# A change to a kernel

A Trainium2 kernel in raw Bass. Each change is traced through the code before it is run; then its result is given, and at the end why.

## The inputs

From the reference program:

~~~python
D_MODEL = 2048
BATCH = 1
SEQ = 512
DEPTH = 1
HEAD_DIM = 64
N_Q_HEADS = 16
N_KV_HEADS = 4
Q_PER_KV = N_Q_HEADS // N_KV_HEADS
ATTN_WIDTH = N_Q_HEADS * HEAD_DIM
KV_WIDTH = N_KV_HEADS * HEAD_DIM
WINDOW = 128
BLOCK = 128
ROPE_THETA = 500000.0
ROT_DIM = HEAD_DIM // 4
CONV_WIDTH = D_MODEL // 2
CONV_K = 3
N_MEM = 256
X_HEADS = 4
X_HEAD_DIM = 128
X_WIDTH = X_HEADS * X_HEAD_DIM
D_FF = -(-8 * D_MODEL // (3 * 256)) * 256
IN_SIZES = (ATTN_WIDTH, KV_WIDTH, KV_WIDTH, CONV_WIDTH, CONV_WIDTH, CONV_WIDTH, D_MODEL, D_MODEL)
IN_WIDTH = sum(IN_SIZES)
EPS = 1e-6
kernel_name = "hybrid_swa_sink_shortconv_gated_merge"
_drawn_inputs = setup_inputs
def setup_inputs(seed: int = 0) -> dict:
    key = jax.random.key(seed)
    ks = jax.random.split(key, 20)
    f32 = jnp.float32
    def nrm(k, shape, scale):
        return jax.random.normal(k, shape, f32) * scale
    L, D = DEPTH, D_MODEL
    return {
        "x": nrm(ks[0], (BATCH, SEQ, D), 1.0),
        "mem": nrm(ks[1], (BATCH, N_MEM, D), 1.0),
        "g_mix": 1.0 + nrm(ks[2], (L, D), 0.02),
        "w_in": nrm(ks[3], (L, D, IN_WIDTH), D ** -0.5),
        "conv_w": nrm(ks[4], (L, CONV_K, CONV_WIDTH), CONV_K ** -0.5),
        "sinks": nrm(ks[5], (L, N_Q_HEADS), 0.5),
        "w_attn_o": nrm(ks[6], (L, ATTN_WIDTH, D), ATTN_WIDTH ** -0.5),
        "w_conv_o": nrm(ks[7], (L, CONV_WIDTH, D), CONV_WIDTH ** -0.5),
        "w_out": nrm(ks[8], (L, D, D), D ** -0.5),
        "g_xattn": 1.0 + nrm(ks[9], (L, D), 0.02),
        "g_mem": 1.0 + nrm(ks[10], (L, D), 0.02),
        "w_xq": nrm(ks[11], (L, D, X_WIDTH), D ** -0.5),
        "w_xkv": nrm(ks[12], (L, D, 2 * X_WIDTH), D ** -0.5),
        "w_xo": nrm(ks[13], (L, X_WIDTH, D), X_WIDTH ** -0.5),
        "g_ffn": 1.0 + nrm(ks[14], (L, D), 0.02),
        "w_gate_up": nrm(ks[15], (L, D, 2 * D_FF), D ** -0.5),
        "w_down": nrm(ks[16], (L, D_FF, D), D_FF ** -0.5),
        "g_final": 1.0 + nrm(ks[17], (D,), 0.02),
    }
def setup_inputs(seed=0):
    import zlib
    import numpy as np
    out = dict(_drawn_inputs(seed))
    spreads = {}
    factors = {'g_mix': 2.914,
     'sinks': 64.0,
     'g_xattn': 8.0,
     'g_mem': 8.0,
     'g_ffn': 14.119,
     'g_final': 7.987}
    for name, (base, spread) in spreads.items():
        noise = np.random.default_rng([zlib.crc32(name.encode()), seed]).standard_normal(out[name].shape)
        drawn = base * np.exp(spread * noise) if base else spread * noise
        out[name] = __import__('jax').numpy.asarray(drawn.astype(out[name].dtype))
    for name, factor in factors.items():
        out[name] = (out[name] * factor).astype(out[name].dtype)
    return out
~~~

## The kernel

This version passes the check below. Parts that the changes do not touch are left out, as marked.

~~~python
from contextlib import ExitStack
import numpy as np
import concourse.bass as bass
from concourse import mybir
F32 = mybir.dt.float32
F32R = mybir.dt.float32r
ACT = mybir.ActivationFunctionType
ALU = mybir.AluOpType
P = 128
D = 2048
SEQ = 512
NMEM = 256
KT = D // P
TT = SEQ // P
MT = NMEM // P
# ... lines 16 to 25 left out
XH = 4
XHD = 128
# ... lines 28 to 40 left out
B_MERGE = B_CONV + 6 * KT
MERGE_BLOCKS = 2 * KT + 2 * CT
B_WOUT = B_MERGE + 4 * MERGE_BLOCKS
B_XQ = B_WOUT + 4 * KT
B_XK = B_XQ + KT
B_XV = B_XK + KT
B_XO = B_XV + KT
B_G0 = B_XO + 4 * XH
B_U0 = B_G0 + KT
# ... lines 50 to 54 left out
G_MERGE = 9
G_WOUT = G_MERGE + 16
G_XQ = G_WOUT + 4
G_XK = G_XQ + 1
G_XV = G_XK + 1
G_XO = G_XV + 1
G_G0 = G_XO + 4
G_U0 = G_G0 + 1
G_FFN = G_U0 + 1
G_LAST = G_FFN + 6 * (FG - 1)
RAW = 4
# ... lines 66 to 71 left out
def build(nc, x, mem, g_mix, w_in, conv_w, sinks, w_attn_o, w_conv_o, w_out, g_xattn, g_mem,
          w_xq, w_xkv, w_xo, g_ffn, w_gate_up, w_down, g_final, rope, out):
    with ExitStack() as ctx:
        def sem(name):
            return ctx.enter_context(nc.semaphore(name))
        KB = 1024
# ... lines 78 to 80 left out
        def at(name, off, shape, dt=F32):
            return nc.alloc_sbuf_tensor_at(name, shape, dt, offset=base + off)
        h_hi = at("h_hi", 0, [P, KT, SEQ], F32R)
# ... lines 84 to 91 left out
        acc = at("acc", 96 * KB, [P, KT, SEQ])
# ... lines 93 to 103 left out
        mem_t = at("mem_t", 128 * KB, [P, KT, 2, NMEM], F32R)
        xo_t = at("xo_t", 128 * KB, [P, XH, 2, SEQ], F32R)
        xq_t = at("xq_t", 160 * KB, [P, XH, SEQ])
        kx = at("kx", 168 * KB, [P, XH, NMEM])
        vx = at("vx", 172 * KB, [P, MT, XH * XHD])
        px = at("px", 176 * KB, [P, XH * TT, NMEM])
        act_t = at("act_t", 144 * KB, [P, 4, 2, SEQ], F32R)
        up = at("up", 160 * KB, [P, 4, SEQ])
# ... lines 112 to 118 stand in the diff
        mask = at("mask", o, [P, 256]); o += KB
        ident = at("ident", o, [P, P]); o += 512
        ones = at("ones", o, [P, P]); o += 512
        prow = at("prow", 192 * KB, [88, P])
# ... lines 123 to 126 left out
        rcol = at("rcol", o + 32, [P, TT])
        rtm = at("rtm", o + 64, [P, TT])
        ssm = at("ssm", o + 96, [P, MT])
        rmem = at("rmem", o + 128, [P, MT])
        rtm2 = at("rtm2", o + 160, [P, MT])
        rtp = at("rtp", o + 192, [P, TT])
# ... lines 133 to 135 left out
        st_x = at("st_x", o, [P, 4, XH * TT])
        o += 256
        gmix, gx, gm, gf = (par[:, KT * i:KT * i + KT] for i in range(4))
        assert o <= size, o
        bank = [ctx.enter_context(nc.psum_tensor(f"bank{i}", [P, 512], F32)) for i in range(8)]
        A, B = bank[0:4], bank[4:8]
        def banks(g):
            if g < G_MERGE:
                return B if g >= G_CONV or g == 1 else A
            return A if g % 2 else B
# ... lines 146 to 156 left out
        s_done = sem("bank_done")
        s_freed = sem("bank_freed")
# ... lines 159 to 164 left out
        s_rcol = sem("x_rstd_ready")
        s_rT = sem("rstd_broadcast")
        s_rbc = sem("rbc_ready")
# ... lines 168 to 182 left out
        s_mg = sem("merged_tiles")
        s_mhi = sem("merged_hi_ready")
        s_mlo = sem("merged_lo_ready")
# ... lines 186 to 191 stand in the diff
        s_mthi = sem("mem_hi_ready")
        s_mtlo = sem("mem_lo_ready")
        s_xs = sem("xscores_done")
        s_xm = sem("xmax_ready")
        s_xe = sem("xexp_done")
        s_xp = sem("xprobs_ready")
        s_xpT = sem("xprobs_transposed")
        s_xpt = sem("xprobs_t_ready")
        s_xoo = sem("xheads_done")
        s_xohi = sem("xheads_hi_ready")
        s_xolo = sem("xheads_lo_ready")
# ... lines 203 to 211 stand in the diff
        s_var = sem("variance_ready")
        s_root = sem("root_ready")
        s_v = sem("vector_step")
        block = ctx.enter_context(nc.Block())
        @block.sync
        def _(sp):
# ... lines 218 to 224 left out
            def load(n0, per, i, c, w, row, col):
                n = n0 + c
                free = 2 * (n - RAW) + 2
                if i is None:
                    if n >= RAW:
                        sp.wait_ge(s_lo, free)
                    src = w[row:row + 256, col:col + 512].rearrange("(b p) n -> p b n", p=P)
                    sp.dma_start(raw[:, n % RAW, :, :], src).then_inc(s_raw[n % RAW], 16)
                else:
                    need = sp.to_reg(i * (2 * per) + free)
                    src = w[bass.ds(row, 256), bass.ds(col, 512)].rearrange("(b p) n -> p b n", p=P)
                    sp.dma_start(raw[:, n % RAW, :, :], src).wait_op(s_lo, need, "sem-ge").then_inc(s_raw[n % RAW], 16)
# ... lines 237 to 301 left out
        def _(pe):
            def wait_block(b0, per, i, k):
                pe.wait_ge(s_lo, b0 + k + 1 + (i * per if i is not None else 0))
            def columns(bk, k, n, hi, lo, width=SEQ, wait_bank=None):
                s = k % SPL
                for j in range(4):
# ... lines 308 to 313 left out
                    mm = pe.matmul(o_, w_lo[:, s, c], hi, start=False, stop=(k == n - 1))
                    if k == n - 1:
                        mm.then_inc(s_done, 1)
                if k < n - 1:
                    mm.then_inc(s_used, 1)
            def rows(bk, k, n, hi, lo, tiles, inc, wait_bank=None):
                s = k % SPL
                for j in range(tiles):
                    if k == 0 and wait_bank:
                        wait_bank(j)
                    c = slice(j * P, (j + 1) * P)
                    pe.matmul(bk[j][:, :], hi[:, c], w_hi[:, s, :], start=(k == 0), stop=False)
                    pe.matmul(bk[j][:, :], hi[:, c], w_lo[:, s, :], start=False, stop=False)
                    mm = pe.matmul(bk[j][:, :], lo[:, c], w_hi[:, s, :], start=False, stop=(k == n - 1))
                    if k == n - 1:
                        mm.then_inc(s_done, inc)
                if k < n - 1:
# ... lines 331 to 336 stand in the diff
                if kg == 0:
                    pe.wait_ge(s_x[t], 16)
                if m >= 8:
                    pe.wait_ge(s_xlo, m - 7)
                for q in range(4):
                    k = 4 * kg + q
                    mm = pe.transpose(bank[m % 8][:, q * P:(q + 1) * P], x_nat[:, t, k * P:(k + 1) * P], ident[:, :])
                mm.then_inc(s_xT, 1)
                if m == 3:
                    pe.wait_ge(s_prow, 80)
                    pe.transpose(bank[7][:, 0:88], prow[:, :], ident[0:88, 0:88]).then_inc(s_parT, 1)
                if m == 6:
                    pe.wait_ge(s_par, 1)
            def qkv_transposes(g, t):
                pe.wait_ge(s_stage, 4 * g + t + 1)
                src = stage[:, t, :, :].rearrange("p h d -> p (h d)") if g < 2 else kdup[:, t, :, :, :].rearrange("p h a d -> p (h a d)")
                for q in range(4):
                    mm = pe.transpose(banks(g)[t][:, q * P:(q + 1) * P], src[:, q * P:(q + 1) * P], ident[:, :])
                mm.then_inc(s_tr, 1)
            for g in range(3):
                for k in range(KT):
# ... lines 358 to 360 left out
                    if g == 1 and k == 0:
                        pe.wait_ge(s_rbc, 1)
                    if g == 2 and k == 0:
# ... lines 364 to 374 stand in the diff
            def scores(u):
                p, n = divmod(u, TT)
                c0 = 0 if n else P
# ... lines 378 to 380 left out
                for e in range(2):
                    r = slice(HD * e, HD * e + HD)
                    mm = pe.matmul((S0, S1)[e][:, c0:256], q_t[r, p, n * P:(n + 1) * P],
                                   k_t[r, p // 2, (n - 1) * P + c0:(n + 1) * P], start=True, stop=True)
                mm.then_inc(s_s, 1)
            def probs_transposes(u):
# ... lines 387 to 396 left out
                mm.then_inc(s_pT, 1)
# ... lines 398 to 427 left out
            with pe.Fori(0, 4) as i:
                b, g = B_MERGE, G_MERGE
                for kind in range(4):
                    n = KT if kind % 2 == 0 else CT
                    for k in range(n):
                        wait_block(b, MERGE_BLOCKS, i, k)
                        if kind % 2 == 0:
                            hi, lo = h_hi[:, k, :], h_lo[:, k, :]
                        else:
                            if kind == 1:
                                pe.wait_ge(s_clo, k + 1)
                            src = conv_t if kind == 1 else attn_t
                            hi, lo = src[:, k, 0, :], src[:, k, 1, :]
                        columns(banks(g), k, n, hi, lo, wait_bank=freed(g, 16, i))
                    b += n
                    g += 1
            with pe.Fori(0, 2) as i:
                for c in range(2):
                    for k in range(KT):
                        wait_block(B_WOUT + KT * c, 2 * KT, i, k)
                        pe.wait_ge(s_mlo, k + 1)
                        columns(banks(G_WOUT + c), k, KT, mrg_t[:, k, 0, :], mrg_t[:, k, 1, :],
                                wait_bank=freed(G_WOUT + c, 8, i))
            for k in range(KT):
# ... lines 452 to 519 stand in the diff
                for k in range(KT):
                    wait_block(b, per_b, i, k)
# ... lines 522 to 530 stand in the diff
                        wait_block(b + 4 * c, per_b, i, k)
                        if c == 0:
                            pe.wait_ge(s_alo, alo + k + 1 + (i * 4 if i is not None else 0))
                        columns(banks(g + c), k, 4, act_t[:, k, 0, :], act_t[:, k, 1, :], wait_bank=freed(g + c, per_g, i))
            hidden(G_G0, B_G0, 0, 0, None, norm=True)
            pe.wait_ge(s_rbc, 3)
            hidden(G_U0, B_U0, 0, 0, None)
            with pe.Fori(0, FG - 1) as i:
                hidden(G_FFN, B_FFN, 24, FFN_BLOCKS, i)
                down(G_FFN + 1, B_FFN + KT, 0, 24, FFN_BLOCKS, i)
# ... lines 541 to 557 stand in the diff
                    mm = pe.transpose(bk[:, q * P:(q + 1) * P], acc[:, 4 * kg + q, t * P:(t + 1) * P], ident[:, :])
                mm.then_inc(s_fT, 1)
        @block.scalar
        def _(act):
            def hi(b0, g, k, gain=None, per=0, gper=0, i=None):
                n = (b0 + k) // 2
                s = (b0 + k) % SPL
                if k % 2 == 0:
                    act.wait_ge(s_raw[n % RAW], 16 * (n // RAW + 1) + (i * (2 * per) if i is not None else 0))
                if k == SPL - 1 and g:
                    act.wait_ge(s_done, 4 * g + (i * (4 * gper) if i is not None else 0))
                elif b0 + k >= SPL:
                    before = g if k >= SPL else g - 1
                    act.wait_ge(s_used, b0 + k - SPL + 1 - before + (i * (per - gper) if i is not None else 0))
                sc = 1.0 if gain is None else gain[:, k:k + 1]
                nc.scalar.activation(w_hi[:, s, :], raw[:, n % RAW, (b0 + k) % 2, :], ACT.Copy, scale=sc).then_inc(s_hi, 1)
            def group(b0, g, n, gain=None, per=0, gper=0, i=None, after=None):
                for k in range(n):
                    hi(b0, g, k, gain, per, gper, i)
                    if after and n > 4 and 4 <= k < 8:
                        after(k - 4)
                if after and n <= 4:
                    for j in range(4):
                        after(j)
# ... lines 582 to 590 left out
            def root(n, dst, var):
                act.wait_ge(s_var, n)
                nc.scalar.activation(dst, var, ACT.Sqrt).then_inc(s_root, 1)
# ... lines 594 to 651 left out
            def gate(g, func, gper=0, i=None):
                def f(j):
                    act.wait_ge(s_freed, 4 * g + j + 1 + (i * (4 * gper) if i is not None else 0))
                    nc.scalar.activation(tile4[:, j, :], tile4[:, j, :], func).then_inc(s_gate, 1)
                return f
            def merged_hi(k):
                if k == 0:
                    act.wait_ge(s_done, 4 * (G_MERGE + 13) + 4)
                if k == 8:
                    act.wait_ge(s_done, 4 * (G_MERGE + 15) + 4)
                if k >= 8:
                    act.wait_ge(s_mg, k + 1)
                nc.scalar.activation(mrg_t[:, k, 0, :], acc[:, k, :], ACT.Copy).then_inc(s_mhi, 1)
            M, G, MB = B_MERGE, G_MERGE, MERGE_BLOCKS
            group(M, G, KT, gmix, after=conv_hi)
            with act.Fori(0, 3) as i:
                group(M + KT, G + 1, CT, None, MB, 4, i, gate(G, ACT.Sigmoid, 4, i))
                group(M + KT + CT, G + 2, KT, gmix, MB, 4, i)
                group(M + 2 * KT + CT, G + 3, CT, None, MB, 4, i, gate(G + 2, ACT.Sigmoid, 4, i))
                group(M + MB, G + 4, KT, gmix, MB, 4, i)
            M += 3 * MB
            G += 12
            group(M + KT, G + 1, CT, after=gate(G, ACT.Sigmoid))
            act.wait_ge(s_mg, 8)
            for k in range(KT):
                hi(M + KT + CT, G + 2, k, gmix)
# ... lines 678 to 754 stand in the diff
                group(b + KT, g + 1, 4, None, per, 6, i, gate(g, ACT.Silu, 6, i))
                for c in range(1, 4):
                    group(b + KT + 4 * c, g + 1 + c, 4, None, per, 6, i)
                group(b + 2 * KT, g + 5, KT, gf, per, 6, i)
            group(B_LAST, G_LAST, 4, after=hidden_hi(4 * (FG - 1)))
# ... lines 760 to 766 stand in the diff
            for j in range(4):
                f_sq(3)(j)
            root(5, rcol[:, :], rtm[:, :])
        @block.vector
        def _(dve):
            step = [0]
            def link(ins):
                ins.then_inc(s_v, 1)
                step[0] += 1
                dve.wait_ge(s_v, step[0])
            def rsqrt(n, dst, var, tmp, total):
                nc.vector.tensor_scalar(var, total, 1.0 / D, EPS, ALU.mult, ALU.add).then_inc(s_var, 1)
                dve.wait_ge(s_root, n)
                link(nc.vector.reciprocal(dst, dst))
                link(nc.vector.tensor_tensor(tmp, dst, dst, ALU.mult))
                link(nc.vector.tensor_tensor(tmp, tmp, var, ALU.mult))
                link(nc.vector.tensor_scalar(tmp, tmp, -0.5, 1.5, ALU.mult, ALU.add))
                return nc.vector.tensor_tensor(dst, dst, tmp, ALU.mult)
            def lo(b0, per, i, k, g=None):
                n = (b0 + k) // 2
                s = (b0 + k) % SPL
                dve.wait_ge(s_hi, b0 + k + 1 + (i * per if i is not None else 0))
                src = raw[:, n % RAW, (b0 + k) % 2, :]
                if g is None:
                    nc.vector.tensor_tensor(w_lo[:, s, :], src, w_hi[:, s, :], ALU.subtract).then_inc(s_lo, 1)
                else:
                    nc.vector.scalar_tensor_tensor(w_lo[:, s, :], src, g[:, k:k + 1], w_hi[:, s, :],
                                                   ALU.mult, ALU.subtract).then_inc(s_lo, 1)
            def group(b0, n, g=None, per=0, i=None, after=None):
                for k in range(n):
                    lo(b0, per, i, k, g)
                    if after and n > 4 and 3 <= k < 7:
                        after(k - 3)
                if after and n <= 4:
                    for j in range(4):
                        after(j)
            def out_of(g, j, per=0, i=None):
                dve.wait_ge(s_freed, 4 * g + j + 1 + (i * per if i is not None else 0))
            def done(g, j, per=0, i=None):
                dve.wait_ge(s_done, 4 * g + j + 1 + (i * per if i is not None else 0))
# ... lines 807 to 872 left out
            def heads_lo(u):
                p, n = divmod(u, TT)
                dve.wait_ge(s_ohi, u + 1)
                for e in range(2):
                    r = slice(HD * e, HD * e + HD)
                    q = slice(n * P, (n + 1) * P)
                    ins = nc.vector.tensor_tensor(attn_t[r, p, 1, q], A[3][r, e * P:(e + 1) * P], attn_t[r, p, 0, q], ALU.subtract)
# ... lines 880 to 926 left out
                            conv_out(g - 1)
                        if 0 <= slot - 8 < UNITS:
                            masked(slot - 8)
# ... lines 930 to 935 stand in the diff
                def f(j):
                    done(g, j, per, i)
                    dve.wait_ge(s_gate, gates + j + 1 + (i * gper if i is not None else 0))
                    dst = acc[:, t + j, :] if i is None else acc[:, bass.ds(i * 4 + t + j, 1), :].rearrange("p a n -> p (a n)")
                    nc.vector.tensor_tensor(dst if first else tile4[:, j, :], banks(g)[j][:, :], tile4[:, j, :],
                                            ALU.mult).then_inc(s_freed, 1)
                    if not first:
                        out_of(g, j, per, i)
                        nc.vector.tensor_tensor(dst, dst, tile4[:, j, :], ALU.add).then_inc(s_mg, 1)
# ... lines 945 to 960 left out
            def merged_lo(k):
                dve.wait_ge(s_mhi, k + 1)
                nc.vector.tensor_tensor(mrg_t[:, k, 1, :], acc[:, k, :], mrg_t[:, k, 0, :], ALU.subtract).then_inc(s_mlo, 1)
            group(M + KT, CT, None, after=gate_out(G))
            for k in range(KT):
                lo(M + KT + CT, 0, None, k, gmix)
                if 3 <= k < 7:
                    branch_out(G + 1, True, 24, 12)(k - 3)
                if k >= 10:
                    merged_lo(k - 10)
# ... lines 971 to 1075 stand in the diff
                    dve.wait_ge(s_gate, gates + j + 1 + (i * 4 if i is not None else 0))
                    nc.vector.tensor_tensor(up[:, j, :], banks(g)[j][:, :], rbc[:, :], ALU.mult).then_inc(s_freed, 1)
                    out_of(g, j, per, i)
                    nc.vector.tensor_tensor(tile4[:, j, :], up[:, j, :], tile4[:, j, :], ALU.mult).then_inc(s_upp, 1)
                    dve.wait_ge(s_ahi, n0 + j + 1 + (i * 4 if i is not None else 0))
                    nc.vector.tensor_tensor(act_t[:, j, 1, :], tile4[:, j, :], act_t[:, j, 0, :], ALU.subtract).then_inc(s_alo, 1)
                return f
            def down_out(g, c, per=0, i=None):
                def f(j):
                    done(g, j, per, i)
                    t = 4 * c + j
                    nc.vector.tensor_tensor(acc[:, t, :], acc[:, t, :], banks(g)[j][:, :], ALU.add).then_inc(s_freed, 1)
                return f
            group(B_U0, KT, gf, after=gate_out(G_G0))
            with dve.Fori(0, FG - 1) as i:
                b, per = B_FFN, FFN_BLOCKS
                group(b, KT, gf, per, i, hidden_out(G_FFN - 1, 32, 0, 24, i))
                group(b + KT, 4, None, per, i, gate_out(G_FFN, 24, i))
                for c in range(1, 4):
                    group(b + KT + 4 * c, 4, None, per, i, down_out(G_FFN + c, c - 1, 24, i))
                group(b + 2 * KT, KT, gf, per, i, down_out(G_FFN + 4, 3, 24, i))
            group(B_LAST, 4, after=hidden_out(G_LAST - 1, 32 + 4 * (FG - 1), 4 * (FG - 1)))
            def last_out(g, c):
                def f(j):
# ... lines 1100 to 1120 stand in the diff
                bk = bank[(m + 1) % 8] if FB is A else bank[(m + 5) % 8]
                dve.wait_ge(s_fT, m + 1)
                f = slice(512 * kg, 512 * kg + 512)
                nc.vector.scalar_tensor_tensor(y_out[:, t, f], bk[:, :], rcol[:, t:t + 1], gfin[:, f],
# ... lines 1125 to 1142 left out
~~~

## The check

Each version is built for the chip and then run in the instruction-level simulator with its race detector on. The run must end, and the outputs must be finite and agree with the reference within bounds. A version can fail by a data race, a semaphore race, a deadlock, NaN or inf, wrong values, a read of memory that it has not written, or a refusal by the build. The simulator fills memory that was never written with NaN and refuses most reads of bytes that still belong to an earlier tile.

## Change 1, to the kernel above

~~~diff
--- before.py
+++ after.py
@@ -112,7 +112,7 @@
         gfin = at("gfin", 176 * KB, [P, D])
         y_out = at("y_out", 0, [P, TT, D])
         tile4 = at("tile4", 192 * KB, [P, 4, SEQ])
-        pt_x = at("pt_x", 192 * KB, [P, 2, MT, SEQ])
+        pt_x = at("pt_x", 96 * KB, [P, XH, MT, SEQ])
         o = 200 * KB
         rbc = at("rbc", o, [P, SEQ]); o += 2 * KB
         pt_s = at("pt_s", o, [P, 2, 2, P]); ssq = at("ssq", o, [P, SEQ]); o += 2 * KB
@@ -186,6 +186,9 @@
         s_hs = sem("h_sum_ready")
         s_hhi = sem("h_hi_ready")
         s_hlo = sem("h_lo_ready")
+        s_sqr = sem("squares_ready")
+        s_sqa = sem("squares_added")
+        s_sum = sem("squares_summed")
         s_ssm = sem("mem_squares_ready")
         s_mn = sem("mem_normalised")
         s_mT = sem("mem_transposed")
@@ -203,9 +206,6 @@
         s_upp = sem("hidden_ready")
         s_ahi = sem("hidden_hi_ready")
         s_alo = sem("hidden_lo_ready")
-        s_fsq = sem("final_squares_ready")
-        s_fs = sem("final_sum_done")
-        s_fr = sem("final_rstd_ready")
         s_fT = sem("final_transposed")
         s_y = sem("y_ready")
         s_out = sem("out_stored")
@@ -331,6 +331,17 @@
                     mm.then_inc(s_used, 1)
             def freed(g, per=0, i=None):
                 return lambda j: pe.wait_ge(s_freed, 4 * (g - 2) + j + 1 + (i * per if i is not None else 0))
+            def square_sums(bk, n):
+                pe.wait_ge(s_sqa, n)
+                for t in range(TT):
+                    mm = pe.matmul(bk[:, t:t + 1], ssq[:, t * P:(t + 1) * P], ones[:, 0:1], start=True, stop=True)
+                mm.then_inc(s_sum, 1)
+            def broadcast_rstd(bk, n):
+                pe.wait_ge(s_rcol, n)
+                for t in range(TT):
+                    mm = pe.matmul(bk[:, t * P:(t + 1) * P], rcol[:, t:t + 1].to_broadcast([P, P]), ident[:, :],
+                                   start=True, stop=True)
+                mm.then_inc(s_rT, 1)
             pe.wait_ge(s_const, 3)
             for m in range(TT * 4):
                 t, kg = divmod(m, 4)
@@ -364,11 +375,7 @@
                         pe.wait_ge(s_qkv, 4)
                     rows(banks(g), k, KT, h_hi[:, k, :], h_lo[:, k, :], TT, 1)
                     if g == 0 and k == 13:
-                        pe.wait_ge(s_rcol, 1)
-                        for t in range(TT):
-                            mm = pe.matmul(B[0][:, t * P:(t + 1) * P], rcol[:, t:t + 1].to_broadcast([P, P]), ident[:, :],
-                                           start=True, stop=True)
-                        mm.then_inc(s_rT, 1)
+                        broadcast_rstd(B[0], 1)
                     if g and 6 <= k < 10:
                         qkv_transposes(g - 1, k - 6)
             S0, S1, PT, O = A
@@ -452,68 +459,69 @@
                 wait_block(B_XQ, 0, None, k)
                 pe.wait_ge(s_hlo, k + 1)
                 columns(banks(G_XQ), k, KT, h_hi[:, k, :], h_lo[:, k, :], wait_bank=freed(G_XQ))
-                if k == 8:
-                    pe.wait_ge(s_hs, 2 * KT)
-                    pe.matmul(B[0][:, :], ones[:, :], ssq[:, :], start=True, stop=True).then_inc(s_rT, 1)
-                    pe.wait_ge(s_mn, MT)
-                if 9 <= k < 13:
-                    for m in range(2 * (k - 9), 2 * (k - 9) + 2):
-                        t, kg = divmod(m, 4)
+                if k == 9:
+                    square_sums(B[0], KT)
+                if k == 12:
+                    broadcast_rstd(B[0], 2)
+                if 10 <= k < 14:
+                    for m in range(2 * (k - 10), 2 * (k - 10) + 2):
+                        kg, t = divmod(m, MT)
                         if m == 0:
-                            pe.wait_ge(s_rbc, 2)
-                        if m >= 4:
-                            pe.wait_ge(s_mtlo, m - 3)
+                            pe.wait_ge(s_mn, MT)
+                        if m >= 3:
+                            pe.wait_ge(s_mtlo, m - 2)
                         for q in range(4):
-                            mm = pe.transpose(B[m % 4][:, q * P:(q + 1) * P],
+                            mm = pe.transpose(B[1 + m % 3][:, q * P:(q + 1) * P],
                                               mem_n[:, t, (4 * kg + q) * P:(4 * kg + q + 1) * P], ident[:, :])
                         mm.then_inc(s_mT, 1)
             for k in range(KT):
                 wait_block(B_XK, 0, None, k)
                 if k == 0:
                     pe.wait_ge(s_mtlo, 8)
+                    pe.wait_ge(s_rbc, 2)
                 columns(banks(G_XK), k, KT, mem_t[:, k, 0, :], mem_t[:, k, 1, :], width=NMEM)
-            XU = XH * TT
-            for k in range(KT):
-                wait_block(B_XV, 0, None, k)
-                rows(banks(G_XV), k, KT, mem_t[:, k, 0, :], mem_t[:, k, 1, :], MT, 2, wait_bank=freed(G_XV))
-                h, t = divmod(k, TT)
-                if k == 0:
+            def x_scores(u):
+                h, t = divmod(u, TT)
+                if u == 0:
                     pe.wait_ge(s_freed, 4 * G_XK + 4)
-                if k >= 2:
-                    pe.wait_ge(s_xe, k - 1)
-                pe.matmul(B[k % 2][:, 0:NMEM], xq_t[:, h, t * P:(t + 1) * P], kx[:, h, :],
+                if u >= 4:
+                    pe.wait_ge(s_xe, u - 3)
+                pe.matmul(B[u % 4][:, 0:NMEM], xq_t[:, h, t * P:(t + 1) * P], kx[:, h, :],
                           start=True, stop=True).then_inc(s_xs, 1)
             def x_transposes(h):
                 for c in range(MT):
                     if h:
                         pe.wait_ge(s_xpt, 2 * (h - 1) + c + 1)
+                    else:
+                        pe.wait_ge(s_freed, 4 * G_XQ + 3 + c)
                     for t in range(TT):
                         pe.wait_ge(s_xp, TT * h + t + 1)
-                        mm = pe.transpose(B[2 + c][:, t * P:(t + 1) * P], px[:, TT * h + t, c * P:(c + 1) * P], ident[:, :])
+                        mm = pe.transpose(A[2 + c][:, t * P:(t + 1) * P], px[:, TT * h + t, c * P:(c + 1) * P], ident[:, :])
                     mm.then_inc(s_xpT, 1)
-            def x_heads(h):
+            for k in range(KT):
+                wait_block(B_XV, 0, None, k)
+                rows(banks(G_XV), k, KT, mem_t[:, k, 0, :], mem_t[:, k, 1, :], MT, 2, wait_bank=freed(G_XV))
+                if 1 <= k < 9:
+                    x_scores(2 * (k - 1))
+                    x_scores(2 * (k - 1) + 1)
+                if 5 <= k < 12 and k % 2:
+                    x_transposes((k - 5) // 2)
+            for h in range(XH):
                 if h == 0:
                     pe.wait_ge(s_freed, 4 * G_XV + 4)
                 pe.wait_ge(s_xpt, 2 * h + 2)
-                if h >= 2:
-                    pe.wait_ge(s_xolo, h - 1)
                 for c in range(MT):
-                    mm = pe.matmul(A[2 + h % 2][:, :], vx[:, c, h * XHD:(h + 1) * XHD], pt_x[:, h % 2, c, :],
+                    mm = pe.matmul(B[h][:, :], vx[:, c, h * XHD:(h + 1) * XHD], pt_x[:, h, c, :],
                                    start=(c == 0), stop=(c == MT - 1))
                 mm.then_inc(s_xoo, 1)
-            x_transposes(0)
-            for h in range(1, XH):
-                x_transposes(h)
-                x_heads(h - 1)
-            x_heads(XH - 1)
             for c in range(4):
                 for k in range(XH):
                     wait_block(B_XO + XH * c, 0, None, k)
                     pe.wait_ge(s_xolo, k + 1)
                     def wb(j):
-                        if c < 2:
-                            pe.wait_ge(s_xolo, XH)
-                        if c:
+                        if c == 0:
+                            pe.wait_ge(s_xolo, j + 1)
+                        if c >= 2:
                             pe.wait_ge(s_freed, 4 * (G_XO + c - 2) + j + 1)
                     columns(banks(G_XO + c), k, XH, xo_t[:, k, 0, :], xo_t[:, k, 1, :], wait_bank=wb)
             def hidden(g, b, per_g, per_b, i, norm=False):
@@ -522,9 +530,10 @@
                     if norm:
                         pe.wait_ge(s_hlo, KT + k + 1)
                     columns(banks(g), k, KT, h_hi[:, k, :], h_lo[:, k, :], wait_bank=freed(g, per_g, i))
-                    if norm and k == 8:
-                        pe.wait_ge(s_hs, 4 * KT)
-                        pe.matmul(A[0][:, :], ones[:, :], ssq[:, :], start=True, stop=True).then_inc(s_rT, 1)
+                    if norm and k == 12:
+                        square_sums(A[0], 2 * KT)
+                    if norm and k == 14:
+                        broadcast_rstd(A[0], 3)
             def down(g, b, alo, per_g, per_b, i):
                 for c in range(4):
                     for k in range(4):
@@ -541,17 +550,14 @@
                 hidden(G_FFN + 5, B_FFN + 2 * KT, 24, FFN_BLOCKS, i)
             down(G_LAST, B_LAST, 4 * (FG - 1), 0, 0, None)
             FB = banks(G_LAST)
-            pe.wait_ge(s_fsq, KT)
-            for t in range(TT):
-                mm = pe.matmul(FB[0][:, t:t + 1], ssq[:, t * P:(t + 1) * P], ones[:, 0:1], start=True, stop=True)
-            mm.then_inc(s_fs, 1)
+            square_sums(FB[0], 3 * KT)
             for m in range(TT * 4):
                 t, kg = divmod(m, 4)
                 bk = bank[(m + 1) % 8] if FB is A else bank[(m + 5) % 8]
                 if m >= 7:
                     pe.wait_ge(s_y, m - 7 if m > 7 else 1)
                 if m == 7:
-                    pe.wait_ge(s_fr, 1)
+                    pe.wait_ge(s_rcol, 4)
                 if m >= 8:
                     pe.wait_ge(s_y, m - 7)
                 for q in range(4):
@@ -678,77 +684,105 @@
                 if k >= 8:
                     merged_hi(k - 8)
             group(M + 2 * KT + CT, G + 3, CT, after=gate(G + 2, ACT.Sigmoid))
-            def h_hi_sq(t, j, src, sq):
-                act.wait_ge(s_hs, 2 * t + 1)
-                nc.scalar.activation(h_hi[:, t % KT, :], src, ACT.Copy)
-                nc.scalar.activation(sq, src, ACT.Square).then_inc(s_hhi, 1)
+            def h_part(t, src):
+                act.wait_ge(s_hs, t + 1)
+                nc.scalar.activation(h_hi[:, t % KT, :], src, ACT.Copy).then_inc(s_hhi, 1)
+            def square(t, src, dst):
+                if t % KT >= 4:
+                    act.wait_ge(s_sqa, t - 3)
+                nc.scalar.activation(dst, src, ACT.Square).then_inc(s_sqr, 1)
+            def wout_after(t):
+                j = t % 4
+                h_part(t, tile4[:, j, :])
+                square(t, tile4[:, j, :], acc[:, 12 + j, :])
             for k in range(KT):
                 hi(B_WOUT, G_WOUT, k)
                 if k >= 6 and k < 14:
                     merged_hi(k + 2)
             for c in range(1, 4):
-                group(B_WOUT + KT * c, G_WOUT + c, KT, after=lambda j: h_hi_sq(4 * (c - 1) + j, j, tile4[:, j, :], acc[:, 12 + j, :]))
-                if c == 2:
-                    for t in range(MT):
+                for k in range(KT):
+                    hi(B_WOUT + KT * c, G_WOUT + c, k)
+                    if k in (4, 6, 8, 10):
+                        wout_after(4 * (c - 1) + k // 2 - 2)
+                    if c == 3 and k in (5, 11):
+                        t = k // 11
                         if t:
                             act.wait_ge(s_ssm, t)
                         else:
                             act.wait_ge(s_mem, 16)
                         nc.scalar.activation(mem_sq[:, :], mem_n[:, t, :], ACT.Square, accum_out=ssm[:, t:t + 1]).then_inc(s_ssm, 1)
-            root(2, rmem[:, :], rtm2[:, :])
+                    if c == 3 and k == 12:
+                        root(2, rmem[:, :], rtm2[:, :])
+            def mem_hi(m):
+                kg, t = divmod(m, MT)
+                act.wait_ge(s_mT, m + 1)
+                nc.scalar.activation(mem_t[:, 4 * kg:4 * kg + 4, 0, t * P:(t + 1) * P],
+                                     B[1 + m % 3][:, :].rearrange("p (k q) -> p k q", k=4), ACT.Copy).then_inc(s_mthi, 1)
+            def rbc_out(bk, n):
+                act.wait_ge(s_rT, n)
+                nc.scalar.activation(rbc[:, :], bk[:, :], ACT.Copy).then_inc(s_rbc, 1)
             for k in range(KT):
                 hi(B_XQ, G_XQ, k, gx)
-                if 4 <= k < 8:
-                    h_hi_sq(12 + k - 4, k - 4, tile4[:, k - 4, :], acc[:, 12 + k - 4, :])
-                if k == 12:
-                    root(3, rbc[:, :], acc[:, 8, :])
-                if 12 <= k < 16:
-                    for m in range(2 * (k - 12), 2 * (k - 12) + 2):
-                        t, kg = divmod(m, 4)
-                        act.wait_ge(s_mT, m + 1)
-                        nc.scalar.activation(mem_t[:, 4 * kg:4 * kg + 4, 0, t * P:(t + 1) * P],
-                                             B[m % 4][:, :].rearrange("p (k q) -> p k q", k=4), ACT.Copy).then_inc(s_mthi, 1)
-            group(B_XK, G_XK, KT, gm)
+                if k in (4, 6, 8, 10):
+                    wout_after(12 + k // 2 - 2)
+                if k == 13:
+                    root(3, rcol[:, :], rtm[:, :])
+                if k >= 13:
+                    mem_hi(2 * (k - 13))
+                    mem_hi(2 * (k - 13) + 1)
+                if k == 15:
+                    rbc_out(B[0], 2)
+            for k in range(KT):
+                hi(B_XK, G_XK, k, gm)
+                if k == 0:
+                    mem_hi(6)
+                    mem_hi(7)
             def x_exp(u):
                 act.wait_ge(s_xm, u + 1)
-                nc.scalar.activation(px[:, u, :], B[u % 2][:, 0:NMEM], ACT.Exp, bias=st_x[:, 1, u:u + 1],
+                nc.scalar.activation(px[:, u, :], B[u % 4][:, 0:NMEM], ACT.Exp, bias=st_x[:, 1, u:u + 1],
                                      scale=XHD ** -0.5, accum_out=st_x[:, 2, u:u + 1]).then_inc(s_xe, 1)
             for k in range(KT):
                 hi(B_XV, G_XV, k, gm)
-                if k >= 4:
-                    x_exp(k - 4)
-            for u in range(12, 16):
-                x_exp(u)
-            for k in range(XH):
+                if 4 <= k < 12:
+                    x_exp(2 * (k - 4))
+                    x_exp(2 * (k - 4) + 1)
+                if k >= 9 and k % 2:
+                    h = (k - 9) // 2
+                    for c in range(MT):
+                        act.wait_ge(s_xpT, 2 * h + c + 1)
+                        nc.scalar.activation(pt_x[:, h, c, :], A[2 + c][:, :], ACT.Copy).then_inc(s_xpt, 1)
+            for k in range(XH - 1):
                 hi(B_XO, G_XO, k)
-            def x_hi(h):
+            act.wait_ge(s_done, 4 * G_XV + 4)
+            nc.scalar.activation(vx[:, 1, :], banks(G_XV)[1][:, :], ACT.Copy).then_inc(s_freed, 2)
+            hi(B_XO, G_XO, XH - 1)
+            for h in range(XH):
                 act.wait_ge(s_xoo, h + 1)
-                nc.scalar.activation(xo_t[:, h, 0, :], A[2 + h % 2][:, :], ACT.Copy).then_inc(s_xohi, 1)
-            for h in range(XH):
-                for c in range(MT):
-                    act.wait_ge(s_xpT, 2 * h + c + 1)
-                    if h >= 2:
-                        act.wait_ge(s_xoo, h - 1)
-                    nc.scalar.activation(pt_x[:, h % 2, c, :], B[2 + c][:, :], ACT.Copy).then_inc(s_xpt, 1)
-                if h:
-                    x_hi(h - 1)
-            x_hi(XH - 1)
-            def xo_after(c):
-                return lambda j: h_hi_sq(KT + 4 * c + j, j, acc[:, 4 * c + j, :], tile4[:, j, :])
-            for c in range(1, 4):
-                group(B_XO + XH * c, G_XO + c, XH, after=xo_after(c - 1))
+                nc.scalar.activation(xo_t[:, h, 0, :], B[h][:, :], ACT.Copy).then_inc(s_xohi, 1)
+            for n in range(4, 16):
+                hi(B_XO + n // 4 * 4, G_XO + n // 4, n % 4)
+                if n >= 7:
+                    h_part(KT + n - 7, acc[:, n - 7, :])
             for k in range(KT):
                 hi(B_G0, G_G0, k, gf)
-                if 4 <= k < 8:
-                    xo_after(3)(k - 4)
-                if k == 12:
-                    root(4, rbc[:, :], up[:, 0, :])
+                if k < 7:
+                    h_part(KT + 9 + k, acc[:, 9 + k, :])
+                if 6 <= k < 14:
+                    for t in (2 * (k - 6), 2 * (k - 6) + 1):
+                        square(KT + t, acc[:, t, :], tile4[:, t % 4, :])
             def hidden_hi(n0, i=None):
                 def f(j):
                     act.wait_ge(s_upp, n0 + j + 1 + (i * 4 if i is not None else 0))
                     nc.scalar.activation(act_t[:, j, 0, :], tile4[:, j, :], ACT.Copy).then_inc(s_ahi, 1)
                 return f
-            group(B_U0, G_U0, KT, gf, after=gate(G_G0, ACT.Silu))
+            for k in range(KT):
+                hi(B_U0, G_U0, k, gf)
+                if k == 0:
+                    root(4, rcol[:, :], rtm[:, :])
+                if k == 2:
+                    rbc_out(A[0], 3)
+                if 4 <= k < 8:
+                    gate(G_G0, ACT.Silu)(k - 4)
             with act.Fori(0, FG - 1) as i:
                 b, g, per = B_FFN, G_FFN, FFN_BLOCKS
                 group(b, g, KT, gf, per, 6, i, hidden_hi(0, i))
@@ -760,7 +794,7 @@
             def f_sq(c):
                 def f(j):
                     act.wait_ge(s_freed, 4 * (G_LAST + c) + j + 1)
-                    nc.scalar.activation(tile4[:, j, :], acc[:, 4 * c + j, :], ACT.Square).then_inc(s_hhi, 1)
+                    square(2 * KT + 4 * c + j, acc[:, 4 * c + j, :], tile4[:, j, :])
                 return f
             for c in range(1, 4):
                 group(B_LAST + 4 * c, G_LAST + c, 4, after=f_sq(c - 1))
@@ -930,6 +964,8 @@
             def gate_out(g, per=0, i=None):
                 def f(j):
                     done(g, j, per, i)
+                    if g == G_G0:
+                        dve.wait_ge(s_rbc, 3)
                     nc.vector.tensor_tensor(tile4[:, j, :], banks(g)[j][:, :], rbc[:, :], ALU.mult).then_inc(s_freed, 1)
                 return f
             def branch_out(g, first, gates, t, per=0, gper=0, i=None):
@@ -971,105 +1007,121 @@
             for k in range(6, 8):
                 merged_lo(k)
             group(M + 2 * KT + CT, CT, None, after=gate_out(G + 2))
-            def h_sum(g, t, j, dst):
+            def h_sum(g, t, dst):
+                j = t % 4
                 done(g, j)
                 nc.vector.tensor_tensor(dst, banks(g)[j][:, :], h_hi[:, t % KT, :], ALU.add).then_inc(s_freed, 1)
                 dve.wait_ge(s_freed, 4 * g + j + 1)
                 nc.vector.tensor_tensor(dst, dst, h_lo[:, t % KT, :], ALU.add).then_inc(s_hs, 1)
-            def h_split(t, src, sq):
+            def h_part(t, src):
                 dve.wait_ge(s_hhi, t + 1)
                 nc.vector.tensor_tensor(h_lo[:, t % KT, :], src, h_hi[:, t % KT, :], ALU.subtract).then_inc(s_hlo, 1)
+            def add_square(t, sq):
+                dve.wait_ge(s_sqr, t + 1)
                 if t % KT == 0:
-                    nc.vector.tensor_copy(ssq[:, :], sq).then_inc(s_hs, 1)
+                    nc.vector.tensor_copy(ssq[:, :], sq).then_inc(s_sqa, 1)
                 else:
-                    dve.wait_ge(s_hs, 2 * t)
-                    nc.vector.tensor_tensor(ssq[:, :], ssq[:, :], sq, ALU.add).then_inc(s_hs, 1)
-            def residual(g, c, t0, dst, sq):
-                def f(j):
-                    t = t0 + 4 * c + j
-                    h_sum(g, t, j, dst(4 * c + j, j))
-                    h_split(t, dst(4 * c + j, j), sq(j))
-                return f
+                    dve.wait_ge(s_sqa, t)
+                    nc.vector.tensor_tensor(ssq[:, :], ssq[:, :], sq, ALU.add).then_inc(s_sqa, 1)
+            def wout_after(c, k):
+                if k in (5, 7, 9, 11):
+                    t = 4 * c + (k - 5) // 2
+                    h_part(t, tile4[:, t % 4, :])
+                    add_square(t, acc[:, 12 + t % 4, :])
+                if k in (3, 5, 7, 9):
+                    t = 4 * c + (k - 3) // 2
+                    h_sum(G_WOUT + c, t, tile4[:, t % 4, :])
             for k in range(KT):
                 lo(B_WOUT, 0, None, k)
                 if 3 <= k < 7:
                     branch_out(G + 3, False, 28, 12)(k - 3)
                 if k >= 8:
                     merged_lo(k)
-            w_dst, w_sq = (lambda t, j: tile4[:, j, :]), (lambda j: acc[:, 12 + j, :])
             for c in range(1, 4):
-                group(B_WOUT + KT * c, KT, after=residual(G_WOUT + c - 1, c - 1, 0, w_dst, w_sq))
+                for k in range(KT):
+                    lo(B_WOUT + KT * c, 0, None, k)
+                    wout_after(c - 1, k)
                 if c == 3:
                     dve.wait_ge(s_ssm, MT)
                     link(rsqrt(2, rmem[:, :], rtm2[:, :], rtp[:, 0:MT], ssm[:, :]))
                     for t in range(MT):
                         nc.vector.tensor_scalar(mem_n[:, t, :], mem_n[:, t, :], rmem[:, t:t + 1], None, ALU.mult).then_inc(s_mn, 1)
-            def rstd_rows(n, bk, var, tmp):
-                dve.wait_ge(s_rT, n)
-                rsqrt(n + 1, rbc[:, :], var, tmp, bk[:, :]).then_inc(s_rbc, 1)
-                dve.wait_ge(s_rbc, n)
+            def rstd(n, bk):
+                dve.wait_ge(s_sum, n)
+                rsqrt(n + 2, rcol[:, :], rtm[:, :], rtp[:, :], bk[:, 0:TT]).then_inc(s_rcol, 1)
+                dve.wait_ge(s_rcol, n + 1)
             def mem_lo(m):
-                t, kg = divmod(m, 4)
+                kg, t = divmod(m, MT)
                 dve.wait_ge(s_mthi, m + 1)
                 ks, ts = slice(4 * kg, 4 * kg + 4), slice(t * P, (t + 1) * P)
-                nc.vector.tensor_tensor(mem_t[:, ks, 1, ts], B[m % 4][:, :].rearrange("p (k q) -> p k q", k=4),
+                nc.vector.tensor_tensor(mem_t[:, ks, 1, ts], B[1 + m % 3][:, :].rearrange("p (k q) -> p k q", k=4),
                                         mem_t[:, ks, 0, ts], ALU.subtract).then_inc(s_mtlo, 1)
             for k in range(KT):
                 lo(B_XQ, 0, None, k, gx)
-                if 3 <= k < 7:
-                    residual(G_WOUT + 3, 3, 0, w_dst, w_sq)(k - 3)
+                wout_after(3, k)
                 if k == 12:
-                    rstd_rows(2, B[0], acc[:, 8, :], acc[:, 9, :])
-                if k >= 12:
-                    for m in range(2 * (k - 12), 2 * (k - 12) + 2):
-                        mem_lo(m)
+                    rstd(1, B[0])
+                if k >= 13:
+                    mem_lo(2 * (k - 13))
+                    mem_lo(2 * (k - 13) + 1)
             def xq_out(j):
                 done(G_XQ, j)
+                if j == 0:
+                    dve.wait_ge(s_rbc, 2)
                 nc.vector.tensor_tensor(xq_t[:, j, :], banks(G_XQ)[j][:, :], rbc[:, :], ALU.mult).then_inc(s_freed, 1)
             def kx_out(j):
                 done(G_XK, j)
                 nc.vector.tensor_copy(kx[:, j, :], banks(G_XK)[j][:, 0:NMEM]).then_inc(s_freed, 1)
             def x_max(u):
                 dve.wait_ge(s_xs, u + 1)
-                link(nc.vector.tensor_reduce(st_x[:, 0, u:u + 1], B[u % 2][:, 0:NMEM], mybir.AxisListType.X, ALU.max))
+                link(nc.vector.tensor_reduce(st_x[:, 0, u:u + 1], B[u % 4][:, 0:NMEM], mybir.AxisListType.X, ALU.max))
                 nc.vector.tensor_scalar(st_x[:, 1, u:u + 1], st_x[:, 0, u:u + 1], -(XHD ** -0.5), None, ALU.mult).then_inc(s_xm, 1)
             def x_norm(u):
                 dve.wait_ge(s_xe, u + 1)
                 link(nc.vector.reciprocal(st_x[:, 3, u:u + 1], st_x[:, 2, u:u + 1]))
                 nc.vector.tensor_scalar(px[:, u, :], px[:, u, :], st_x[:, 3, u:u + 1], None, ALU.mult).then_inc(s_xp, 1)
-            group(B_XK, KT, gm, after=xq_out)
+            for k in range(KT):
+                lo(B_XK, 0, None, k, gm)
+                if k == 0:
+                    mem_lo(6)
+                    mem_lo(7)
+                if 3 <= k < 7:
+                    xq_out(k - 3)
             for k in range(KT):
                 lo(B_XV, 0, None, k, gm)
-                if k == 3:
+                if k == 2:
                     for j in range(4):
                         kx_out(j)
-                if k >= 4:
-                    x_max(k - 4)
-                if k >= 5:
-                    x_norm(k - 5)
-            for u in range(12, 16):
-                x_max(u)
-                x_norm(u - 1)
-            x_norm(15)
-            for k in range(XH):
+                if 5 <= k < 13:
+                    x_norm(2 * (k - 5))
+                    x_norm(2 * (k - 5) + 1)
+                if 4 <= k < 12:
+                    x_max(2 * (k - 4))
+                    x_max(2 * (k - 4) + 1)
+            for k in range(XH - 1):
                 lo(B_XO, 0, None, k)
-            for j in range(MT):
-                done(G_XV, 2 * j + 1)
-                nc.vector.tensor_copy(vx[:, j, :], banks(G_XV)[j][:, :]).then_inc(s_freed, 2)
+            done(G_XV, 1)
+            nc.vector.tensor_copy(vx[:, 0, :], banks(G_XV)[0][:, :]).then_inc(s_freed, 2)
+            lo(B_XO, 0, None, XH - 1)
             for h in range(XH):
                 dve.wait_ge(s_xohi, h + 1)
-                nc.vector.tensor_tensor(xo_t[:, h, 1, :], A[2 + h % 2][:, :], xo_t[:, h, 0, :], ALU.subtract).then_inc(s_xolo, 1)
-            x_dst, x_sq_ = (lambda t, j: acc[:, t, :]), (lambda j: tile4[:, j, :])
-            for c in range(1, 4):
-                group(B_XO + XH * c, XH, after=residual(G_XO + c - 1, c - 1, KT, x_dst, x_sq_))
-            def first_gate(j):
-                residual(G_XO + 3, 3, KT, x_dst, x_sq_)(j)
+                nc.vector.tensor_tensor(xo_t[:, h, 1, :], B[h][:, :], xo_t[:, h, 0, :], ALU.subtract).then_inc(s_xolo, 1)
+            def xo_after(n):
+                t = n - 6
+                if 0 <= t < KT:
+                    h_sum(G_XO + t // 4, KT + t, acc[:, t, :])
+                if 1 <= t < KT + 1:
+                    h_part(KT + t - 1, acc[:, t - 1, :])
+            for n in range(4, 16):
+                lo(B_XO + n // 4 * 4, 0, None, n % 4)
+                xo_after(n)
             for k in range(KT):
                 lo(B_G0, 0, None, k, gf)
-                if 3 <= k < 7:
-                    first_gate(k - 3)
-                if k == 12:
-                    rstd_rows(3, A[0], up[:, 0, :], up[:, 1, :])
+                xo_after(16 + k)
+                if 7 <= k < 15:
+                    for t in (2 * (k - 7), 2 * (k - 7) + 1):
+                        add_square(KT + t, tile4[:, t % 4, :])
+            rstd(2, A[0])
             def hidden_out(g, gates, n0, per=0, i=None):
                 def f(j):
                     done(g, j, per, i)
@@ -1100,21 +1152,14 @@
                     t = 4 * c + j
                     done(g, j)
                     nc.vector.tensor_tensor(acc[:, t, :], acc[:, t, :], banks(g)[j][:, :], ALU.add).then_inc(s_freed, 1)
-                    dve.wait_ge(s_hhi, 2 * KT + t + 1)
-                    if t == 0:
-                        nc.vector.tensor_copy(ssq[:, :], tile4[:, j, :]).then_inc(s_fsq, 1)
-                    else:
-                        dve.wait_ge(s_fsq, t)
-                        nc.vector.tensor_tensor(ssq[:, :], ssq[:, :], tile4[:, j, :], ALU.add).then_inc(s_fsq, 1)
+                    add_square(2 * KT + t, tile4[:, j, :])
                 return f
             for c in range(1, 4):
                 group(B_LAST + 4 * c, 4, after=last_out(G_LAST + c - 1, c - 1))
             for j in range(4):
                 last_out(G_LAST + 3, 3)(j)
             FB = banks(G_LAST)
-            dve.wait_ge(s_fs, 1)
-            rsqrt(5, rcol[:, :], rtm[:, :], rtp[:, :], FB[0][:, 0:TT]).then_inc(s_fr, 1)
-            dve.wait_ge(s_fr, 1)
+            rstd(3, FB[0])
             dve.wait_ge(s_gfin, 16)
             for m in range(TT * 4):
                 t, kg = divmod(m, 4)
~~~

### Trace

1. The diff, hunk by hunk.
 - `pt_x` moves from 192 KB to 96 KB and grows to [P, XH, MT, SEQ].
 - Semaphores `s_sqr`, `s_sqa`, `s_sum` are added; `s_fsq`, `s_fs`, `s_fr` go.
 - PE gains `square_sums` and `broadcast_rstd`, and group 0 calls the latter on `B[0]`.
 - PE in XQ: sums at k=9, broadcast at k=12, mem transposes at k=10 to 13 in `B[1 + m % 3]`. XV: `x_scores` in `B[u % 4]`, transposes in `A[2 + c]`, heads in `B[h]`.
 - PE `hidden` and the tail use the new helpers.
 - ACT: `h_part`, `square`, `wout_after`; mem squares at c=3, k=5 and 11; `root(2)` at c=3, k=12; `root(3)` at XQ k=13; `rbc_out`; exp, `pt_x`, `vx` and XO work; `root(4)` at U0 k=0.
 - ACT `f_sq` calls `square`.
 - DVE `gate_out` waits on `s_rbc` for G_G0.
 - DVE: `h_sum`, `h_part`, `add_square`, `wout_after`, `rstd`, mem, x and XO schedules, final sums.

2. `pt_x` space. It takes 4·2·512·4 = 16 KiB, bytes 96 to 112 KB, over `acc[0..7]`. Can live `acc` be overwritten? Merged reads of `acc` precede the W_out sums; the squares use `acc[12..15]`, bytes 120 to 128 KB. `acc[t]` is next written by `h_sum(G_XO...)` after `done`, and that increment follows the head matmuls on PE, whose matmuls complete in program order by the Trainium skill (TensorE page). No growth of the total results. The addresses of `mem_n` and `mem_sq` are left out.

3. Group 0: `broadcast_rstd(B[0], 1)` has the same wait, matmuls and increment as the removed lines. Closed.

4. W_out squares, c=1. ACT at k=4 does `h_part(0)`, waiting `s_hs` 1; DVE supplies it at k=3 by `h_sum(t=0)`. ACT `square(0)` writes `acc[12]`; DVE at k=5 subtracts and copies to `ssq`. For t=4 at c=2, `h_sum` rewrites `tile4[0]`: does ACT still read it? DVE's `add_square(0)` waited for `s_sqr` 1, and that sits earlier in DVE's stream. `square(4)` waits `s_sqa` 1 before rewriting `acc[12]`. Closed.

5. W_out, c=3, ACT stream. The lines run inside `for k in range(KT)`: `hi(B_WOUT + KT * c, G_WOUT + c, k)`, `wout_after` at k=4, 6, 8, 10, mem squares at k=5 and 11, then `if c == 3 and k == 12:` `root(2, rmem[:, :], rtm2[:, :])`. `root(2)` starts with `act.wait_ge(s_var, n)`, so ACT must see `s_var` ≥ 2 before it issues `hi` for k=13, 14, 15.

6. Who raises `s_var` to 2? In the printed code only `rsqrt` does, through `nc.vector.tensor_scalar(var, total, ...).then_inc(s_var, 1)`, one per call, with calls numbered to match `root(n)`: 2 for mem, then 3, 4, 5. The call for 1 belongs to the left-out input norm. Before the mem call the count is therefore 1. Call 2 is `link(rsqrt(2, rmem[:, :], ...))`.

7. Where does call 2 stand on DVE? The added lines are `for k in range(KT):` with `lo(B_WOUT + KT * c, 0, None, k)` and `wout_after(c - 1, k)` in its body; the context line `if c == 3:` has the indentation of that `for`, so it runs after k=15. DVE must pass `lo` for k=13, 14 and 15 first.

8. What does `lo` at k=13 need? `dve.wait_ge(s_hi, b0 + k + 1)`, with b0 = B_WOUT + 48, so `s_hi` ≥ B_WOUT + 62. `s_hi` is raised by ACT's `hi`, once per block. After `hi` at k=12 the count is B_WOUT + 61. The next increment lies behind `root(2)` in ACT's stream. ScalarE's queue is strict FIFO by the Trainium skill (PSUM page), so nothing passes the wait.

9. Could ACT's earlier steps let DVE jump ahead? DVE at c=3 reaches k=12 (its `wout_after(2, 11)` needs `s_sqr` 12, which ACT gives at k=10) and then stops at k=13. It never reaches `dve.wait_ge(s_ssm, MT)`. ACT waits for `s_var` 2, DVE waits for `s_hi` B_WOUT + 62, and each is raised only by the other. PE is held too, at `wait_block` for block 13 of c=3, since `s_lo` stays at B_WOUT + 61. The removed version had `root(2, ...)` after the whole c loop, with all sixteen `hi` issued, so the circle did not exist there. It does not depend on SPL, nor on DMA timing.

10. Does anything fail earlier? The steps before c=3 k=12 are group 0's unchanged broadcast, the W_out residuals of step 4 and the mem squares. The second mem square waits `s_ssm` 1, then rewrites `mem_sq`; this is ordered. The `h_lo` rewrite in `h_part` follows DVE's own read in `h_sum`, whose `s_hs` increment ACT waited for before raising `s_hhi`. `h_hi` is rewritten by ACT after `s_hs`, and its merge readers on PE finished before W_out, because `done(g, j)` held DVE. No earlier fault appears.

11. The later places, briefly. In XQ, PE k=9 waits `s_sqa` 16, met by DVE k=11. `rstd(1, B[0])` at DVE k=12 meets `root(3)` at ACT k=13, and `hi` at 13 needs nothing from DVE k=13. Transpose m=3 at PE k=11 waits `s_mtlo` 1, from DVE k=13, which needs `hi` 13 and `mem_hi(0)` from m=0 at PE k=10. `B[0]` is overwritten by the broadcast only after `s_rcol` 2, and XK takes it after `s_rbc` 2. The same care was taken for `root(4)`: DVE's `rstd(2, A[0])` follows its whole G0 loop, and ACT's `root(4)` follows its own G0 loop plus one U0 block, so that pair advances.

12. Weighing: one fault is found, and it is certain on every schedule: ACT stops at `root(2)` inside c=3, k=12, while DVE's `rsqrt(2)` lies behind `lo` for k=13 to 15. The forecast is a hang, with no earlier race, refusal or bad read in view.

Verdict before the run: it deadlocks (chance of passing: 3 in 100).

### Result

The version deadlocked.

~~~text
DeadlockException: Deadlock detected!
simulate(): machine quiescent with 19 timeline(s) still parked — deadlock:
  core 0 I-11358: parked on SemWait { wait: SyncWait { sync_type: semaphore, id: 114, ant_name: Some("weights_hi_ready"), wait_mode: sem_ge_imm, wait_value: Some(398), wait_reg: None }, receive_overhead_ns: 7 }
  core 0 I-4640: parked on SemWait { wait: SyncWait { sync_type: semaphore, id: 115, ant_name: Some("weights_lo_ready"), wait_mode: sem_ge_reg, wait_value: None, wait_reg: Some("PE_tmp_4637") }, receive_overhead_ns: 12 }
  core 0 I-570: parked on SemWait { wait: SyncWait { sync_type: semaphore, id: 115, ant_name: Some("weights_lo_ready"), wait_mode: sem_ge_imm, wait_value: Some(398), wait_reg: None }, receive_overhead_ns: 0 }
[cut]
~~~

## Trying a fix

Steps 5 to 9 found this fault. The first printed line parks on `weights_hi_ready` 398, which is step 8's B_WOUT + 62 if B_WOUT is 336, likely since B_CONV is left out. `PE_tmp_4637` marks PE's wait on `weights_lo_ready`. The message is cut, so ACT's wait on `s_var` is not shown.

~~~diff
--- before.py
+++ after.py
@@ -712,5 +712,5 @@
                             act.wait_ge(s_mem, 16)
                         nc.scalar.activation(mem_sq[:, :], mem_n[:, t, :], ACT.Square, accum_out=ssm[:, t:t + 1]).then_inc(s_ssm, 1)
-                    if c == 3 and k == 12:
+                    if c == 3 and k == KT - 1:
                         root(2, rmem[:, :], rtm2[:, :])
             def mem_hi(m):
~~~

ACT now issues the last `hi` of c=3 before `root(2)`, so DVE can finish its `lo` loop, find `s_ssm` at 2 and raise `s_var` to 2. No count or address changes. The new risk is a fault the hang hid: the XQ, XV and G0 interleavings were recounted and advance if SPL is 4, though SPL and the placement of `mem_n` and `mem_sq` are left out. That leaves moderate doubt. Chance of passing: 85 in 100.

The patched version passed the check.

The pass confirms that the hang came from where `root(2)` stood, and that no fault hidden behind it fails the check; the patched version was not run on a chip. The patch cures the fault and adds no wait. It gives up the early start: `root(2)` is issued after the last `hi` of c=3, beside VectorE's call after its loop. The other place to mend is that call, moved into the loop at k=12. The forecast rested on left-out lines for SPL and for the places of `mem_n` and `mem_sq`.

## Why change 1 failed

The rule comes from the code: two in-order engines hang when each one's wait can be met only by an increment that lies behind the other's wait. The Trainium skill's strict FIFO for ScalarE rules out overtaking. Before the change, `root(2)` stood after the whole c loop, so every `hi` that `lo` needed was already issued. A chip would hang too, since the semaphore circle holds on any schedule.

The trace in hindsight. The forecast was right. Steps 7 to 9 decided it, and they hold. Step 6 rested on a left-out call for `s_var` 1, marked as such; B_WOUT itself depends on a left-out constant, but the offset does not. The result agrees with step 10: nothing earlier stopped the run. The pass of the patched version, whose other lines are the same, supports step 11's closings of the later XQ, G0 and U0 exchanges in the simulator.

To carry over. When a handshake between two in-order engines is moved into a loop on one engine, check that the other engine's half is not left behind loop steps that need later iterations of the first.
